# A change to a kernel

A Trainium2 kernel in Tile. Each change is traced through the code before it is run; then its result is given, and at the end why.

## The inputs

From the reference program:

~~~python
D_MODEL = 1024
BATCH = 1
SEQ = 512
DEPTH = 2
GRID_W = 64
CTX_LEN = 256
N_MIXERS = 4
D_FF = -(-8 * D_MODEL // (3 * 256)) * 256
DEEPNORM_ALPHA = (2 * DEPTH) ** 0.25
DEEPNORM_BETA = (8 * DEPTH) ** -0.25
LN_EPS = 1e-5
RMS_EPS = 1e-6
ROPE_BASE = 10000.0
CHUNK = 64
NEG_INF = -1e30
RET_HEADS = 4
RET_DK = D_MODEL // RET_HEADS
RET_DV = 2 * RET_DK
NA_HEADS = 16
NA_DH = D_MODEL // NA_HEADS
NA_WIN_ROWS = 8
NA_WIN_COLS = 16
NA_QBLOCK_W = 16
NA_BAND_W = NA_QBLOCK_W + NA_WIN_COLS
MLA_HEADS = 16
MLA_NOPE = 64
MLA_ROPE = 32
MLA_V = 64
MLA_Q_LORA = 512
MLA_KV_LORA = 256
MLA_QBLOCK = 128
HG_EXPAND = 128
HG_HEADS = D_MODEL // HG_EXPAND
HG_DI = D_MODEL // HG_HEADS
HG_FDIM = HG_HEADS * HG_EXPAND
DEPTH_2 = 1
HEAD_DIM = 64
SCALE = HEAD_DIM ** -0.5
NEG_INF_2 = -1e30
EPS = 1e-6
A_GROUPS = ((128, 1), (512, 4), (2048, 16))
A_HEADS_PER_GROUP = 4
A_HEADS = A_HEADS_PER_GROUP * len(A_GROUPS)
A_WIDTH = A_HEADS * HEAD_DIM
A_OUT = A_HEADS_PER_GROUP * HEAD_DIM
def setup_inputs(seed=0):
    out = dict(first_inputs(seed))
    for name, value in second_inputs(seed + 1).items():
        if name != "x":
            out[name + "_2"] = value
    return out
def setup_inputs(seed=0):
    import zlib
    import numpy as np
    out = dict(_drawn_inputs(seed))
    spreads = {}
    factors = {'ada_b': 4.115, 'na_rpb': 64.0, 'lru_ba_2': 46.386, 'lru_bx_2': 23.389}
    for name, (base, spread) in spreads.items():
        noise = np.random.default_rng([zlib.crc32(name.encode()), seed]).standard_normal(out[name].shape)
        drawn = base * np.exp(spread * noise) if base else spread * noise
        out[name] = jnp.asarray(drawn.astype(out[name].dtype))
    for name, factor in factors.items():
        out[name] = (out[name] * factor).astype(out[name].dtype)
    return out
~~~

## The kernel

This version passes the check below. Parts that the changes do not touch are left out, as marked.

~~~python
import math
from contextlib import ExitStack
import numpy as np
import concourse.bacc as bacc
import concourse.bass as bass
import concourse.tile as tile
from concourse import mybir
from concourse.bass_utils import run_bass_kernel_spmd
F32, F32R, I32 = mybir.dt.float32, mybir.dt.float32r, mybir.dt.int32
AF, ALU = mybir.ActivationFunctionType, mybir.AluOpType
AX = mybir.AxisListType.X
PSUM = bass.MemoryType.PSUM
ALPHA = float(np.float32(4 ** 0.25))
NEG = -1e30
NSLOT = 76
WB = 3
RB = 3
NF = 22
GROUP_BACK = (128, 512, 2048)
GROUP_DIL = (1, 4, 16)
class Nul:
    def __getattr__(self, n):
        return self
    def __call__(self, *a, **k):
        return self
    def __getitem__(self, k):
        return self
NUL = Nul()
class Acts:
    def __init__(self):
        self.lat, self.ctx = {}, {}
    def ap(self, k, hl, part, c0, c1):
        if part == "l":
            return self.lat[k, hl][:, c0:c1]
        o = (k % 2) * 256
        return self.ctx[k // 2, hl][:, o + c0:o + c1]
class Stream:
    def __init__(self, nc, pool, io, order):
        self.nc, self.pool, self.io, self.order = nc, pool, io, order
        self.rec = []
        self.d = self.e = self.f = self.p = 0
        self.raw, self.hl = {}, {}
    def src(self, i):
        name, j = self.order[i]
        return self.io["w_" + name][j]
    def load(self):
        t = self.pool.tile([128, 1024], F32, name="raw", tag="raw", bufs=RB)
        self.nc.sync.dma_start(t, self.src(self.d))
        self.raw[self.d] = t
        self.d += 1
    def pump(self):
        if self.order is None:
            return
        n = len(self.order)
        while self.d < n and self.d - self.e < RB:
            self.load()
        while self.e < n and self.e - self.f < WB:
            raw = self.raw.pop(self.e)
            h = self.pool.tile([128, 1024], F32R, name="wh", tag="wh", bufs=WB)
            l = self.pool.tile([128, 1024], F32R, name="wl", tag="wl", bufs=WB)
            self.nc.scalar.activation(h, raw, AF.Copy)
            self.nc.vector.tensor_tensor(l, raw, h, op=ALU.subtract)
            self.hl[self.e] = (h, l)
            self.e += 1
            if self.d < n:
                self.load()
    def get(self, name, j):
        if self.order is None:
            self.rec.append((name, j))
            return NUL, NUL
        assert self.order[self.p] == (name, j)
        if self.p not in self.hl:
            self.pump()
        self.p += 1
        return self.hl.pop(self.p - 1)
    def done(self, n=1):
        self.f += n
        self.pump()
def interleave(a, na, b, nb):
    ia = ib = 0
    da = db = False
    while not (da and db):
        if db or (not da and ia * nb <= ib * na):
            try:
                next(a)
                ia += 1
            except StopIteration:
                da = True
        else:
            try:
                next(b)
                ib += 1
            except StopIteration:
                db = True
def drain(g):
    for _ in g:
        pass
def body(nc, tc, io, sp, wp, pp, dp, order, stop=None, dbg=None):
    ws = Stream(nc, wp, io, order)
    PE, ACT, DVE, POOL = nc.tensor, nc.scalar, nc.vector, nc.gpsimd
    def S(dt=F32, name="s"):
        return sp.tile([128, 512], dt, name=name, tag="s", bufs=NSLOT)
    def big(name):
        return sp.tile([128, 1584], F32, name=name, tag="big", bufs=2)
    def bank():
        return pp.tile([128, 512], F32, name="bank", tag="bank", bufs=8)
    def small(shape, name, bufs=4, dt=F32):
        return sp.tile(shape, dt, name=name, tag="sm_" + name, bufs=bufs)
    def dump(name, ap):
        if dbg is not None and order is not None and name in dbg:
            nc.sync.dma_start(dbg[name], ap)
    hooks = []
    clock = [0]
    def after(n, fn):
        hooks.append((clock[0] + n, fn))
    def tick(n=1):
        clock[0] += n
        while True:
            due = [h for h in hooks if h[0] <= clock[0]]
            if not due:
                return
            hooks.remove(due[0])
            due[0][1]()
    def flush():
        while hooks:
            hooks.pop(0)[1]()
    background = []
    def bg(n=1):
        for _ in range(n):
            while background:
                try:
                    next(background[0])
                    break
                except StopIteration:
                    background.pop(0)
    ada_done = set()
    def bg_until(*keys):
        while not all(k in ada_done for k in keys):
            bg()
    def split_psum(src, hi, lo, scale=None):
        if scale is None:
            ACT.activation(hi, src, AF.Copy)
            DVE.tensor_tensor(lo, src, hi, op=ALU.subtract)
        else:
            ACT.activation(hi, src, AF.Copy, scale=scale)
            DVE.scalar_tensor_tensor(lo, src, scale, hi, op0=ALU.mult, op1=ALU.subtract)
    def split_sb(src, hi, lo, eng=None):
        ACT.activation(hi, src, AF.Copy)
        (eng or DVE).tensor_tensor(lo, src, hi, op=ALU.subtract)
    def rsqrt(out, v):
        g = small([128, 1], "rs_g", dt=I32)
        h = small([128, 1], "rs_h")
        t = small([128, 1], "rs_t")
        DVE.tensor_scalar(g, v.bitcast(I32), -0.5, float(0x5F3759DF), op0=ALU.mult, op1=ALU.add)
        DVE.tensor_scalar(h, v, -0.5, None, op0=ALU.mult)
        y = g.bitcast(F32)
        for it in range(3):
            DVE.tensor_tensor(t, y, y, op=ALU.mult)
            DVE.tensor_tensor(t, t, h, op=ALU.mult)
            DVE.scalar_tensor_tensor(out if it == 2 else y, t, 1.5, y, op0=ALU.add, op1=ALU.mult)
    def mm3(out, a, b, start, stop):
        PE.matmul(out, a[0], b[0], start=start, stop=False)
        PE.matmul(out, a[0], b[1], start=False, stop=False)
        PE.matmul(out, a[1], b[0], start=False, stop=stop)
    kp = sp
    ident = kp.tile([128, 128], F32, name="ident", tag="ident", bufs=1)
    nc.gpsimd.dma_start(ident, io["ident"])
    NCOL = io["cols"].shape[1] if order is not None else 1
    cols = kp.tile([128, NCOL], F32, name="cols", tag="cols", bufs=1)
    nc.gpsimd.dma_start(cols, io["cols"])
    cofs = COLS
    def col(name, j=0, n=1):
        return cols[:, cofs[name] + j:cofs[name] + j + n]
    ones = kp.tile([128, 128], F32, name="ones", tag="ones", bufs=1)
    DVE.memset(ones, 1.0)
    cond = kp.tile([128, 16], F32, name="cond", tag="cond", bufs=1)
    ACT.activation(cond, col("c", 0, 16), AF.Silu)
    mcol = [[[kp.tile([128, 8], F32, name=f"mc{l}{c}{p}", tag=f"mc{l}{c}{p}", bufs=1) for p in range(2)]
             for c in range(6)] for l in range(2)]
    gate_bc = {}
    def ada_start(chunk):
        rows = [S(name="rows") for _ in range(2)]
        for g in range(2):
            ps = bank()
            for kk in range(4):
                raw = wp.tile([128, 1024], F32, name="raw", tag="raw", bufs=RB)
                nc.sync.dma_start(raw, io["w_ada"][(chunk * 2 + g) * 4 + kk])
                for j in range(2):
                    k = 2 * kk + j
                    PE.matmul(ps[0:2, :], cond[:, 2 * k:2 * k + 2], raw[:, j * 512:j * 512 + 512],
                              start=(k == 0), stop=(k == 7))
            ACT.activation(rows[g][0:2, :], ps[0:2, :], AF.Copy)
        pc = bank()
        for k in range(8):
            PE.matmul(pc[:, 2 * k:2 * k + 2], rows[k // 4][0:2, (k % 4) * 128:(k % 4) * 128 + 128],
                      ident[0:2, 0:2], start=True, stop=True)
        for p in range(2):
            DVE.tensor_tensor(mcol[0][chunk][p], pc[:, p:16:2], col("ada_b", chunk * 8, 8), op=ALU.add)
    def ada_bg(l, chunk, parts):
        acc = {(p, g): None for p in range(parts) for g in range(2)}
        for g in range(2):
            for kk in range(4):
                for j in range(2):
                    k = 2 * kk + j
                    w = S(name="aw")
                    nc.sync.dma_start(w, io["w_ada"][((l * 6 + chunk) * 2 + g) * 4 + kk][:, j * 512:j * 512 + 512])
                    yield
                    for p in range(parts):
# ... lines 209 to 214 left out
        if chunk in (2, 5):
            for p in range(parts):
                gate_bc[l, chunk, p] = []
                for g in range(2):
                    ps = bank()
                    PE.matmul(ps, ones, acc[p, g], start=True, stop=True)
                    t = S(name="gbc")
                    src = io["ada_b"][l:l + 1, chunk * 1024 + g * 512:chunk * 1024 + g * 512 + 512]
                    nc.sync.dma_start(t, src.to_broadcast([128, 512]))
                    DVE.tensor_tensor(t, ps, t, op=ALU.add)
                    gate_bc[l, chunk, p].append(t)
                    yield
        else:
            for p in range(parts):
                pc = bank()
                for k in range(8):
                    PE.matmul(pc[:, k:k + 1], acc[p, k // 4][:, (k % 4) * 128:(k % 4) * 128 + 128],
                              ones[:, 0:1], start=True, stop=True)
                DVE.tensor_tensor(mcol[l][chunk][p], pc[:, 0:8], col("ada_b", l * 48 + chunk * 8, 8), op=ALU.add)
                yield
        ada_done.add((l, chunk))
    def out_banks(parts):
        return {p: bank() for p in parts}
    def t_mm(banks, w, act, ks, kts, cut=None, wk0=0):
        h, l = w
        for k in ks:
            wa = (h[:, (k - wk0) * 128:(k - wk0) * 128 + 128], l[:, (k - wk0) * 128:(k - wk0) * 128 + 128])
            for pi, (wi, xi) in enumerate(((0, 0), (0, 1), (1, 0))):
                for p, b in banks.items():
                    c0, c1 = (0, 256 if p == "c" else 512) if cut is None else cut
                    PE.matmul(b[:, c0:c1], wa[wi], act.ap(k, xi, p, c0, c1),
                              start=(k == kts[0] and pi == 0), stop=(k == kts[-1] and pi == 2))
    def t_gemm(name, j, act, parts, kt=8):
        w = ws.get(name, j)
        banks = out_banks(parts)
        t_mm(banks, w, act, range(kt), range(kt))
        return banks
    def t_gemm_first(keys, act, segs):
        wts = [ws.get(*k) for k in keys]
        parts = []
        for s in segs:
            if s[0] not in parts:
                parts.append(s[0])
        banks = [out_banks(parts) for _ in keys]
        for part, c0, c1, pre in segs:
            if pre is not None:
                pre()
            for b, w in zip(banks, wts):
# ... lines 263 to 265 left out
    def r_mm(out, act, k, part, t0, w, o, n, start, stop):
        mm3(out, [act.ap(k, i, part, t0, t0 + 128) for i in range(2)], [w[i][:, o:o + n] for i in range(2)],
            start, stop)
    def r_sweep(name, base, nslab, act, tiles, k0=0, tail=0, on_tile=None, banks=None, fill=None, first=0,
                pre=None, width=512):
        banks = [bank() for _ in tiles] if banks is None else banks
        kps = 1024 // width
        def part_mm(i, s, w):
            part, t0 = tiles[i]
            for kk in range(kps):
                k = kps * s + kk
                r_mm(banks[i][:, 0:width], act, k0 + k, part, t0, w, kk * width, width, k == 0, k == kps * nslab - 1)
        if first:
            wts = [ws.get(name, base + s) for s in range(first)]
            for i in range(len(tiles)):
# ... lines 281 to 304 left out
    def add_gated(R, i, half, b, gate):
        if gate is None:
            DVE.tensor_tensor(R[i][half], b, R[i][half], op=ALU.add)
        else:
            t = S(name="gt")
            DVE.tensor_tensor(t, b, gate[half], op=ALU.mult)
            POOL.tensor_tensor(R[i][half], t, R[i][half], op=ALU.add)
    stats = {}
    def ln_half(R, i, half):
        if half == 0:
            stats[i] = small([128, 2, 6], "bn", bufs=8)
        DVE.bn_stats(stats[i][:, half, :], R[i][half])
    def ln_rstd(i):
        mv = small([128, 2], "mv", bufs=8)
        DVE.bn_aggr(mv, stats[i])
        v = small([128, 1], "lnv", bufs=8)
        DVE.tensor_scalar(v, mv[:, 1:2], 1e-5, None, op0=ALU.add)
        rstd = small([128, 1], "rstd", bufs=8)
        rsqrt(rstd, v)
        return mv, rstd
    def ln_norm(R, i):
        mv, rstd = ln_rstd(i)
        for half in range(2):
            DVE.tensor_scalar(R[i][half], R[i][half], mv[:, 0:1], rstd, op0=ALU.subtract, op1=ALU.mult)
    def rms_rows(R, i, n=1024):
        ss = small([128, 2], "ss", bufs=8)
        for half in range(2):
            j = S(name="sq")
            ACT.activation(j, R[i][half], AF.Square, accum_out=ss[:, half:half + 1])
        v = small([128, 1], "rv", bufs=8)
        DVE.tensor_tensor(v, ss[:, 0:1], ss[:, 1:2], op=ALU.add)
        DVE.tensor_scalar(v, v, 1.0 / n, 1e-6, op0=ALU.mult, op1=ALU.add)
        rstd = small([128, 1], "rstd", bufs=8)
        rsqrt(rstd, v)
        return rstd
    def to_T(rows, part, c0, act, G, Bc):
        for kb in range(4):
# ... lines 342 to 360 left out
            else:
                for kk in range(2):
# ... lines 363 to 369 left out
                    POOL.tensor_tensor(lo, src, hi, op=ALU.subtract)
    def bcast_row(src, scale):
        out = []
        for half in range(2):
            t = S(name="bc")
            nc.sync.dma_start(t, src[:, half * 512:half * 512 + 512].to_broadcast([128, 512]))
            if scale is not None:
                ACT.activation(t, t, AF.Copy, scale=scale)
            out.append(t)
        return out
    def affine_rows(R, i, ga, ba):
        for half in range(2):
            POOL.tensor_tensor(R[i][half], R[i][half], ga[half], op=ALU.mult)
            POOL.tensor_tensor(R[i][half], R[i][half], ba[half], op=ALU.add)
    def coef(l, ci_sc, ci_sh, p, g=None, b=None):
        G = small([128, 8], "cG", bufs=6)
        Bc = small([128, 8], "cB", bufs=6)
        DVE.tensor_scalar(G, mcol[l][ci_sc][p], 1.0, None, op0=ALU.add)
        if g is None:
            return G, mcol[l][ci_sh][p]
        DVE.tensor_tensor(Bc, G, b, op=ALU.mult)
        DVE.tensor_tensor(Bc, Bc, mcol[l][ci_sh][p], op=ALU.add)
        DVE.tensor_tensor(G, G, g, op=ALU.mult)
        return G, Bc
# ... lines 394 to 400 left out
    U = big("U")
# ... lines 402 to 405 left out
    lg = kp.tile([128, 32], F32, name="lg", tag="lg", bufs=1)
# ... lines 407 to 431 left out
    ygd = [dp.tile([6, 128, 512], F32, name=f"ygd{h}", tag=f"ygd{h}") for h in range(3)]
    def rope(b1, b2, dst):
        t = [S(name="rp") for _ in range(4)]
        DVE.tensor_tensor(t[0], b1, cosT, op=ALU.mult)
        DVE.tensor_tensor(t[1], b2, sinT, op=ALU.mult)
        DVE.tensor_tensor(t[2], b1, sinT, op=ALU.mult)
        DVE.tensor_tensor(t[3], b2, cosT, op=ALU.mult)
        POOL.tensor_tensor(t[0], t[0], t[1], op=ALU.subtract)
        POOL.tensor_tensor(t[2], t[2], t[3], op=ALU.add)
        for j in range(2):
            for hl in range(2):
                dst.lat[j, hl] = S(F32R, "qk")
            split_sb(t[2 * j], dst.lat[j, 0], dst.lat[j, 1], POOL)
# ... lines 445 to 462 left out
    def ret_v(h):
        banks = r_sweep("ret_v", h * 4, 4, aT, TL0, fill=bg)
        V = []
        for i in range(6):
            hi, lo = S(F32R, "v"), S(F32R, "v")
            split_psum(banks[i], hi, lo)
            V.append((hi, lo))
        ws.done()
        return V
    def ret_g(h):
        banks = r_sweep("ret_g", h * 4, 4, aT, TL0, fill=bg)
        out = []
        for i in range(6):
            t = S(name="g")
            ACT.activation(t, banks[i], AF.Silu)
            out.append(t)
        ws.done()
        return out
    def ret_strip(h):
# ... lines 482 to 499 left out
        ACT.activation(st, st, AF.Copy, scale=0.0625)
        return st
    def perm(ap):
        return ap.rearrange("p (r n c) -> p n r c", r=8, n=4)
    def ret_s(q, k, st):
        A = Acts()
# ... lines 506 to 531 left out
    def ret_av(A, V, g, h, sink):
        for i, (part, t0) in enumerate(TL0):
# ... lines 534 to 549 left out
            bg()
    def yg_sink(h, done):
        stage = {}
        def sink(i, part, t0, yg):
# ... lines 554 to 571 left out
    def yg_spill(h):
        def done(stage):
            for f in range(4):
                nc.gpsimd.dma_start(ygd[h][f], stage["l"][f])
            for j in range(2):
                nc.gpsimd.dma_start(ygd[h][4 + j], stage["c"][j])
        return done
    def yg_final(h, stage):
        for f in range(4):
            ygT.lat[4 * h + f, 0], ygT.lat[4 * h + f, 1] = S(F32R, "yT"), S(F32R, "yT")
            split_sb(stage["l"][f], ygT.lat[4 * h + f, 0], ygT.lat[4 * h + f, 1], POOL if f % 2 else DVE)
        for j in range(2):
            ygT.ctx[2 * h + j, 0], ygT.ctx[2 * h + j, 1] = S(F32R, "yT"), S(F32R, "yT")
            split_sb(stage["c"][j], ygT.ctx[2 * h + j, 0], ygT.ctx[2 * h + j, 1])
    def yg_reload(h):
        stage = {"l": [S(name="ygl") for _ in range(4)], "c": [S(name="ygc") for _ in range(2)]}
        for f in range(4):
            nc.sync.dma_start(stage["l"][f], ygd[h][f])
        for j in range(2):
            nc.sync.dma_start(stage["c"][j], ygd[h][4 + j])
        yg_final(h, stage)
    for h in range(4):
        q, k = ret_qk(h)
        st = ret_strip(h)
        V = ret_v(h)
        A = ret_s(q, k, st)
# ... lines 598 to 604 left out
    R = []
    for i in range(6):
        R.append([S(name="R") for _ in range(2)])
        for half in range(2):
            nc.sync.dma_start(R[i][half], io["xr"][i][:, half * 512:half * 512 + 512])
            ACT.activation(R[i][half], R[i][half], AF.Copy, scale=ALPHA)
    def bound(sweep0, sweep1, R, tiles, gates, chain, segs_T, early=True):
        n = len(tiles)
        banks = sweep0()
# ... lines 614 to 618 left out
        def on_tile(i):
            add_gated(R, i, 1, banks1[i], gates[i])
            if early:
                ln_half(R, i, 1)
            chain(i)
            if i >= 2 and i % 2 == 0:
                segs_T(i // 2 - 1)
        banks1 = [None] * n
        sweep1(on_tile, banks1)
    def lazy_banks(store, n):
        for i in range(n):
            store[i] = bank()
        return store
    bg_until((0, 2), (0, 3), (0, 4))
    gates = [gate_bc[0, 2, 1]] * 2 + [gate_bc[0, 2, 0]] * 4
    GF = [coef(0, 4, 3, p, col("ln_g", 0, 8), col("ln_b", 0, 8)) for p in range(2)]
    uT = Acts()
    def segs0(act, GB):
        def T(pair):
            if pair == 0:
                to_T([R[0], R[1]], "c", 0, act, *GB[1])
            else:
                to_T([R[2 * pair], R[2 * pair + 1]], "l", 256 * (pair - 1), act, *GB[0])
        return T
# ... lines 643 to 649 left out
    def ffn1_evac(bg_, bu, fT, j, j0):
# ... lines 651 to 662 left out
        if "c" in bg_:
            DVE.tensor_tensor(tc_[:, 0:256], bu["c"][:, 0:256], tc_[:, 0:256], op=ALU.mult)
            split_sb(tc_[:, 0:256], fT.ap(jj, 0, "c", 0, 256), fT.ap(jj, 1, "c", 0, 256), POOL)
    def ffn1(name, act, parts, j0, j1, first=None):
        fT = Acts()
        for j in range(j0, j1):
# ... lines 669 to 682 left out
    def affine_later(R, idx, ga, ba, then=None):
        for n, i in enumerate(idx):
            def f(i=i):
                affine_rows(R, i, ga, ba)
                if then is not None:
                    then(i)
            after(2 * n + 3, f)
# ... lines 690 to 697 left out
    first = [("c", 0, 256, None), ("l", 0, 256, lambda: T0(2)), ("l", 256, 512, None)]
    for ci, (j0, j1) in enumerate(chunks):
# ... lines 700 to 707 left out
        else:
            bg_until((1, 0), (1, 1))
            GF = [coef(1, 1, 0, p, col("ln_g", 8, 8), col("ln_b", 8, 8)) for p in range(2)]
# ... lines 711 to 718 left out
    h0d = dp.tile([512, 1024], F32, name="h0d", tag="h0d")
    def h0_store(i):
        n = i - 2
        for half in range(2):
            for r in range(8):
                nc.gpsimd.dma_start(h0d[r * 64 + n * 16:r * 64 + n * 16 + 16, half * 512:half * 512 + 512],
                                    R[i][half][r * 16:r * 16 + 16])
    affine_later(R, range(2, 6), ga, ba, h0_store)
    vd = dp.tile([6, 128, 1024], F32, name="vd", tag="vd")
    msk = big("msk")
    nc.sync.dma_start(msk[:, 0:896], io["na_mask"])
    def na_v(half):
        pre = {2: lambda: T1(2)} if half == 0 else {}
        banks = r_sweep("na_v", half * 4, 4, aT, TL0, first=2 if half == 0 else 0, pre=pre, fill=bg)
        for i in range(6):
            t = S(name="vs")
            ACT.activation(t, banks[i], AF.Copy)
            nc.gpsimd.dma_start(vd[i][:, half * 512:half * 512 + 512], t)
        ws.done()
    HT = {}
    def q_stack(ps, scale, qa, qb, ql):
        for q, p0 in ((qa, 0), (qb, 64)):
            for o in (0, 64):
                ACT.activation(q[o:o + 64], ps[p0:p0 + 64], AF.Copy, scale=scale)
            DVE.scalar_tensor_tensor(ql[p0:p0 + 64], ps[p0:p0 + 64], scale, q[p0:p0 + 64], op0=ALU.mult,
                                     op1=ALU.subtract)
    def k_stack(ps, p0, kt):
        ACT.activation(kt[p0:p0 + 64], ps[p0:p0 + 64], AF.Copy)
        DVE.tensor_tensor(kt[64 - p0:128 - p0], ps[p0:p0 + 64], kt[p0:p0 + 64], op=ALU.subtract)
    def na_proj(p):
# ... lines 749 to 753 left out
        A, B = {"o": 0}, {"o": 64}
# ... lines 755 to 759 left out
        raw, rawc = S(name="vr"), S(name="vr")
# ... lines 761 to 790 left out
    def qk_mm(out, H, q0, kt, c0, c1):
        o = H["o"]
        PE.matmul(out, H["q"][:, q0:q0 + 128], kt[:, c0:c1], start=True, stop=False)
        PE.matmul(out, H["ql"][o:o + 64, q0:q0 + 128], kt[o:o + 64, c0:c1], start=False, stop=True)
    KB = ((0, 2), (0, 3), (1, 4), (2, 4))
    def na_bias(h):
        raw = S(name="br")
        nc.sync.dma_start(raw[:, 0:384], io["rpb"][h])
        bm = [S(name="bm"), S(name="bm")]
        v = [bm[0][:, 0:256], bm[1][:, 0:384], bm[1][:, 0:384], bm[0][:, 256:512]]
        POOL.tensor_tensor(v[0], raw[:, 128:384], msk[:, 0:256], op=ALU.add)
        POOL.tensor_tensor(v[1], raw[:, 0:384], msk[:, 256:640], op=ALU.add)
        POOL.tensor_tensor(v[3], raw[:, 0:256], msk[:, 640:896], op=ALU.add)
        return v
    def na_scores(h):
        H = HT[h]
# ... lines 807 to 836 left out
    def na_trans(h):
        H = HT[h]
        H["pt"] = []
        for j in range(6):
# ... lines 841 to 849 left out
            N = 128 * len(ns)
# ... lines 851 to 857 left out
    OT = {}
    def pv(b, H, n0=None):
        for j, (hi, lo, c0, N) in enumerate(H["pt"]):
            v = H["vc"][:, j] if j < 2 else H["v"][:, j - 2]
            PE.matmul(b[:, c0:c0 + N], v, hi, start=(j == 0), stop=False)
            PE.matmul(b[:, c0:c0 + N], v, lo, start=False, stop=(j == 5))
    def na_out(h):
        H = HT.pop(h)
# ... lines 866 to 872 left out
        p0 = (h % 2) * 64
# ... lines 874 to 877 left out
    od = dp.tile([8, 128, 512], F32, name="od", tag="od")
    def na_attn(p):
        for h in (2 * p, 2 * p + 1):
            if h < 16:
                na_scores(h)
                yield
            if h > 0:
                na_trans(h - 1)
                yield
                na_out(h - 1)
                yield
            if h == 16:
                return
# ... lines 891 to 901 left out
    def load_oT(p):
        for hl in range(2):
            oT.lat[p, hl] = S(F32R, "oT2")
        if p in OT:
            t = OT.pop(p)
        else:
            t = S(name="or")
            nc.sync.dma_start(t, od[p])
        split_sb(t, oT.lat[p, 0], oT.lat[p, 1])
# ... lines 911 to 915 left out
    R = []
    for i in range(4):
        R.append([S(name="R") for _ in range(2)])
# ... lines 919 to 921 left out
    GF = coef(1, 4, 3, 0, col("ln_g", 16, 8), col("ln_b", 16, 8))
    uT = Acts()
    def seg1(act, G, B, rows):
        def T(pair):
            to_T([rows[2 * pair], rows[2 * pair + 1]], "l", 256 * pair, act, G, B)
        return T
# ... lines 928 to 936 left out
    first = [("l", 0, 256, None), ("l", 256, 512, lambda: T2(1))]
# ... lines 938 to 940 left out
    X = {}
    def chain_h(i):
        mv, rstd = ln_rstd(i)
        for half in range(2):
            DVE.scalar_tensor_tensor(R[i][half], R[i][half], mv[:, 0:1], ga[half], op0=ALU.subtract, op1=ALU.mult)
            DVE.scalar_tensor_tensor(R[i][half], R[i][half], rstd, ba[half], op0=ALU.mult, op1=ALU.add)
        chain_x(i)
    def chain_x(i):
        rs = rms_rows(R, i)
        X[i] = [S(name="X") for _ in range(2)]
        for half in range(2):
            DVE.tensor_scalar(X[i][half], R[i][half], rs, None, op0=ALU.mult)
# ... lines 953 to 958 left out
    h1d = dp.tile([4, 2, 128, 512], F32, name="h1d", tag="h1d")
# ... lines 960 to 962 left out
    frd = dp.tile([20, 640], F32, name="frd", tag="frd")
    frx = dp.tile([20, 128, 640], F32, name="frx", tag="frx")
    def bias_rows():
        tab, hot = S(name="tab"), [S(name="hot") for _ in range(2)]
        nc.gpsimd.dma_start(tab[0:36, 0:20], io["rel_tab"])
        for g in range(2):
            nc.gpsimd.dma_start(hot[g][0:36, 0:320], io["rel_hot"][:, g * 320:g * 320 + 320])
        for g in range(2):
            b = bank()
            PE.matmul(b[0:20, 0:320], tab[0:36, 0:20], hot[g][0:36, 0:320], start=True, stop=True)
            t = S(name="fr")
            ACT.activation(t[0:20, 0:320], b[0:20, 0:320], AF.Copy)
            nc.gpsimd.dma_start(frd[:, g * 320:g * 320 + 320], t[0:20, 0:320])
        nc.gpsimd.dma_start(frx, frd[:, None, :].to_broadcast([20, 128, 640]))
    def strips(heads):
        t = big("strips")
        if order is not None:
            for i, h in enumerate(heads):
                f = frx[h]
                nc.gpsimd.dma_start(t[:, i * 512:i * 512 + 512],
                                    bass.AP(tensor=f.tensor, offset=f.offset + 127, ap=[[639, 128], [1, 512]]))
        return [t[:, i * 512:i * 512 + 512] for i in range(len(heads))]
    VT = {}
    def v_proj(name, base, nslab, heads, width=512, first=0, pre=None):
        banks = r_sweep(name, base, nslab, hT, TL1, first=first, pre=pre, width=width, fill=bg)
        for i in range(4):
            for g in range(width // 256):
                t = S(F32R, "vt")
                t4 = t.rearrange("p (h x c) -> p h x c", h=4, x=2)
                src = banks[i][:, g * 256:g * 256 + 256].rearrange("p (h c) -> p h c", h=4)
                ACT.activation(t4[:, :, 0, :], src, AF.Copy)
                DVE.tensor_tensor(t4[:, :, 1, :], src, t4[:, :, 0, :], op=ALU.subtract)
                for hh in range(4):
                    VT[heads[g * 4 + hh], i] = t[:, hh * 128:hh * 128 + 128]
        ws.done()
    def b2_proj(qn, kn, t, heads):
# ... lines 999 to 1003 left out
        A, B = {"o": 0}, {"o": 64}
# ... lines 1005 to 1020 left out
    class Soft:
        def __init__(self, heads, st):
            self.heads, self.st = heads, st
            n = len(heads)
            self.n = n
            self.mx, self.nm = small([128, 12], "mx2"), small([128, 4], "nm2")
            self.den = small([128, 12], "den2")
            self.rd = small([128, 4], "rd2")
            self.s = {}
            self.pt = {}
# ... lines 1031 to 1059 left out
        def trans(self, g):
            out = []
            for j in range(4):
# ... lines 1063 to 1065 left out
                N = 128 * (4 - j)
# ... lines 1067 to 1075 left out
        def pv(self, g):
            if g == 0:
                self.o = bank()
            for j, (hi, lo) in enumerate(self.pt.pop(g)):
                v = VT[self.heads[g], j]
                PE.matmul(self.o[:, j * 128:512], v, hi, start=(g == 0 and j == 0), stop=False)
                PE.matmul(self.o[:, j * 128:512], v, lo, start=False, stop=(g == self.n - 1 and j == 3))
        def out(self, dst):
            t = S(name="ot")
            ACT.activation(t[0:64], self.o[64:128], AF.Copy)
            DVE.tensor_tensor(dst, self.o[0:64], t[0:64], op=ALU.add)
    def out_pair(store, j, sf, act):
        if j % 2 == 0:
            store[j // 2] = S(name="oP")
        t = store[j // 2]
        sf.out(t[(j % 2) * 64:(j % 2) * 64 + 64])
        if j % 2 == 1:
            act.lat[j // 2, 0], act.lat[j // 2, 1] = S(F32R, "oT2"), S(F32R, "oT2")
            split_sb(t, act.lat[j // 2, 0], act.lat[j // 2, 1])
# ... lines 1095 to 1114 left out
    CST = {}
# ... lines 1116 to 1134 left out
    def chain(*gs):
        for g in gs:
            yield from g
    def gen(fn, *a, **k):
        fn(*a, **k)
        yield
    def heads_a(t):
        return [2 * t, 2 * t + 1]
    def proj_a(t):
        return b2_proj("b2_qa", "b2_ka", t, heads_a(t))
    def proj_c(t):
        return b2_proj("b2_qc", "b2_kc", t, [12 + 2 * t, 13 + 2 * t])
# ... lines 1147 to 1154 left out
    def vc_gen():
        v_proj("b2_vc", 0, 4, list(range(12, 20)))
        yield
# ... lines 1158 to 1174 left out
    LC = {}
    def lru_prep():
# ... lines 1177 to 1180 left out
        c = kp.tile([128, 48], F32, name="lruc", tag="lruc", bufs=1)
        lam = col("lam", 0, 4)
        m, e, s1, s2, pl = (c[:, 4 * i:4 * i + 4] for i in range(5))
        DVE.tensor_scalar(m, lam, -1.0, 0.0, op0=ALU.mult, op1=ALU.max)
        DVE.tensor_scalar(e, lam, -1.0, None, op0=ALU.mult)
        DVE.tensor_tensor(e, e, lam, op=ALU.min)
        ACT.activation(e, e, AF.Exp)
        DVE.tensor_scalar(s1, e, 2.0, None, op0=ALU.add)
        DVE.reciprocal(s1, s1)
# ... lines 1190 to 1201 left out
    def lru():
# ... lines 1203 to 1205 left out
        for f in range(4):
# ... lines 1207 to 1213 left out
            yield
            ba, bx = bank(), bank()
            PE.matmul(ba, LC["wa"][:, f * 128:f * 128 + 128], t, start=True, stop=True)
            PE.matmul(bx, LC["wx"][:, f * 128:f * 128 + 128], t, start=True, stop=True)
            w[f], ti[f] = S(name="lw"), S(name="li")
            ACT.activation(w[f], ba, AF.Tanh, bias=LC["ba"][:, f:f + 1], scale=0.5)
            ACT.activation(ti[f], bx, AF.Tanh, bias=LC["bx"][:, f:f + 1], scale=0.5)
            ACT.activation(w[f], w[f], AF.Tanh, bias=LC["sp2"][:, f:f + 1], scale=LC["sp2"][:, f:f + 1])
            yield
            DVE.scalar_tensor_tensor(ti[f], ti[f], 1.0, t, op0=ALU.add, op1=ALU.mult)
# ... lines 1224 to 1245 left out
        ada_done.add("lru")
    background.append(lru())
    mT = Acts()
    R = []
    for grp in range(2):
        ms = range(4 * grp, 4 * grp + 4)
        th = {}
        for m in ms:
            for x in range(3):
                b = t_gemm("b2_gt", x * 8 + m, hT, ("l",))
                th[m, x] = S(name="th")
                ACT.activation(th[m, x], b["l"], AF.Tanh, scale=0.5)
                ws.done()
                tick()
                bg(2)
        if grp == 0:
            bg_until("lru")
            for i in range(4):
                R.append([S(name="R") for _ in range(2)])
                for half in range(2):
                    nc.sync.dma_start(R[i][half], h1d[i, half])
        w = ws.get("pa", grp)
        for m in ms:
            b = bank()
            o = (m % 4) * 256
            t_mm({"l": b}, (w[0][:, o:o + 256], w[1][:, o:o + 256]), oa, range(2), range(2))
            DVE.scalar_tensor_tensor(th[m, 0], th[m, 0], 1.0, b, op0=ALU.add, op1=ALU.mult)
        ws.done()
        for m in ms:
            w = ws.get("pbc", m)
            bb, bc = bank(), bank()
            t_mm({"l": bb}, w, ob, range(4), range(4))
            DVE.scalar_tensor_tensor(th[m, 1], th[m, 1], 1.0, bb, op0=ALU.add, op1=ALU.mult)
# ... lines 1279 to 1282 left out
            mT.lat[m, 0], mT.lat[m, 1] = S(F32R, "mT"), S(F32R, "mT")
            ACT.activation(mT.lat[m, 0], th[m, 0], AF.Copy, scale=0.5)
            DVE.scalar_tensor_tensor(mT.lat[m, 1], th[m, 0], 0.5, mT.lat[m, 0], op0=ALU.mult, op1=ALU.subtract)
            ws.done()
            tick()
        dump("mg" + str(grp), th[4 * grp, 0])
# ... lines 1289 to 1292 left out
    none4 = [None] * 4
    bound(lambda: r_sweep("b2_out", 0, 4, mT, TL1),
          lambda f, st: r_sweep("b2_out", 4, 4, mT, TL1, tail=2, on_tile=f, banks=lazy_banks(st, 4)),
          R, TL1, none4, chain_x, T4, early=False)
    del mT
    first = [("l", 0, 256, None), ("l", 256, 512, lambda: T4(1))]
    dump("x2", R[0][0])
    fT = ffn1("b2_gu", uT, ("l",), 0, NF, first)
    gfin = bcast_row(io["g_final"], None)
    def finish(i):
        rs = rms_rows(R, i)
        for half in range(2):
            t = S(name="fin")
            DVE.scalar_tensor_tensor(t, R[i][half], rs, gfin[half], op0=ALU.mult, op1=ALU.mult)
            nc.sync.dma_start(io["out"][i * 128:i * 128 + 128, half * 512:half * 512 + 512], t)
    bound(lambda: r_sweep("b2_dn", 0, 11, fT, TL1),
          lambda f, st: r_sweep("b2_dn", 11, 11, fT, TL1, tail=2, on_tile=f, banks=lazy_banks(st, 4)),
          R, TL1, none4, finish, lambda p: None, early=False)
    return ws.rec
COLS = {}
def _layout(inp):
# ... lines 1314 to 1317 left out
    io = {"xT": allx.T.reshape(8, 128, 768), "xr": allx.reshape(6, 128, 1024)}
    def pack_t(w):
        K, M = w.shape
        return w.reshape(K // 128, 128, M // 128, 128).transpose(2, 1, 0, 3).reshape(M // 128, 128, K)
    def pack_r(w):
        K, N = w.shape
        return w.reshape(K // 256, 2, 128, N // 512, 512).transpose(3, 0, 2, 1, 4).reshape(-1, 128, 1024)
# ... lines 1325 to 1334 left out
    def add(name, a):
        nonlocal pos
        COLS[name] = pos
        pos += a.shape[1]
        cols.append(a)
    def cv(v):
        return v.reshape(-1, 128).T
    w = inp["na_w_qkv"]
    io["w_na_q"], io["w_na_k"], io["w_na_v"] = pack_t(w[:, :1024]), pack_t(w[:, 1024:2048]), pack_r(w[:, 2048:])
    io["w_na_out"] = pack_r(inp["na_w_out"])
    rp = np.zeros((16, 15, 64), f)
    rp[:, :, 16:47] = inp["na_rpb"]
    r, ci = np.arange(8), np.arange(16)
# ... lines 1348 to 1363 left out
    for n, a in (("lru_wa", inp["lru_wa_2"][0]), ("lru_wx", inp["lru_wx_2"][0])):
        d = np.zeros((4, 2, 64, 2, 64), f)
        for i in range(2):
            d[:, i, :, i, :] = a.reshape(4, 2, 64, 64)[:, i]
        io[n] = d.reshape(4, 128, 128).transpose(1, 0, 2).reshape(128, 512)
    sel = np.zeros((4, 20), f)
    for h in range(20):
        sel[h // 4 if h < 12 else 3, h] = 1
# ... lines 1372 to 1390 left out
    io.update(_consts())
    return {k: np.ascontiguousarray(v) for k, v in io.items()}
def _consts():
    f = np.float32
    out = {"ident": np.eye(128, dtype=f)}
    p = np.arange(128)
    u_lat = np.arange(560)[None] - 48 - ((p // 16) * 64 + p % 16)[:, None]
    u_ctx = np.arange(384)[None] - 128 - p[:, None]
    w_ctx = np.arange(640)[None] - 128 - p[:, None]
    out["utab"] = np.concatenate([u_lat, u_ctx, w_ctx], 1).astype(f)
    t = np.arange(512)
    inv = (f(10000.0) ** (-np.arange(64, dtype=f) / f(64))).astype(f)
    ang = np.concatenate([(t // 64).astype(f)[:, None] * inv, (t % 64).astype(f)[:, None] * inv], -1).astype(f)
    tp = t.reshape(8, 4, 16).transpose(1, 0, 2).ravel()
    out["rope"] = np.stack([np.cos(ang)[tp].T, np.sin(ang)[tp].T]).astype(f)
    c = np.arange(64)
    ws_ = np.clip(c - 8, 0, 48)
    ok = (c[None] >= ws_[:, None]) & (c[None] < ws_[:, None] + 16)
    m = np.where(ok, f(0), f(NEG)).astype(f)
    parts = []
    for n, k0, k1 in ((0, 0, 2), (1, 0, 3), (3, 2, 4)):
        t = m[n * 16:n * 16 + 16, k0 * 16:k1 * 16].reshape(1, 16, k1 - k0, 1, 16)
        parts.append(np.broadcast_to(t, (8, 16, k1 - k0, 8, 16)).reshape(128, -1))
    d = 511 - np.arange(640)
    dd = np.maximum(d, 0)
    big = 16 + (np.log(np.maximum(dd, 1).astype(f) / f(16)) / f(math.log(2048 / 16)) * f(16)).astype(np.int32)
    bk = np.where(dd < 16, dd, np.minimum(big, 31))
    hot = np.zeros((36, 640), f)
    hot[bk, np.arange(640)] = d >= 0
    for g in range(4):
        bad = d < 0
        if g < 3:
            bad = bad | (d > GROUP_BACK[g]) | (d % GROUP_DIL[g] != 0)
        hot[32 + g] = np.where(bad, f(NEG), f(0))
    out["rel_hot"] = hot
    out["na_mask"] = np.concatenate(parts, 1)
    return out
def build(nc, arrays, dbg=None, outs=(), **kw):
    io = {n: nc.dram_tensor(n, a.shape, mybir.dt.from_np(a.dtype), kind="ExternalInput").ap()
          for n, a in arrays.items()}
    for n, shape in outs:
        io[n] = nc.dram_tensor(n, shape, F32, kind="ExternalOutput").ap()
    order = body(NUL, NUL, NUL, NUL, NUL, NUL, NUL, None, **kw)
    with tile.TileContext(nc) as tc, ExitStack() as es:
        sp = es.enter_context(tc.tile_pool(name="sb", bufs=1))
        wp = es.enter_context(tc.tile_pool(name="wt", bufs=1))
        pp = es.enter_context(tc.tile_pool(name="ps", bufs=1, space=PSUM))
        dp = es.enter_context(tc.tile_pool(name="dr", bufs=1, space=bass.MemoryType.DRAM))
        es.enter_context(tc.manual_schedule())
        body(nc, tc, io, sp, wp, pp, dp, order, dbg={n: io[n] for n, _ in outs}, **kw)
def kernel(**inputs):
    arrays = _layout({n: np.asarray(a) for n, a in inputs.items()})
    nc = bacc.Bacc("TRN2", target_bir_lowering=False, num_devices=1)
    build(nc, arrays, outs=[("out", (512, 1024))])
    r = run_bass_kernel_spmd(nc, [arrays], core_ids=[0])
    return r.results[0]["out"].reshape(1, 512, 1024)
~~~

## The check

Each version is built for the chip and then run in the instruction-level simulator with its race detector on. The run must end, and the outputs must be finite and agree with the reference within bounds. A version can fail by a data race, a semaphore race, a deadlock, NaN or inf, wrong values, a read of memory that it has not written, or a refusal by the build. The simulator fills memory that was never written with NaN and refuses most reads of bytes that still belong to an earlier tile. Tile gives a tile its slot at its first write; tiles of one tag take their slots in the order in which the code first writes them, while other ready work may be reordered; a deadlock over slots is found when the kernel is built. The race detector takes semaphore waits and drains, with what follows from them, as order. Queue order serves between TensorE's matmuls and transposes, except in the row-tile case below; on another engine it does not order a compute instruction's write after an earlier compute instruction's read, whatever the distance. It also counts as data races, when nothing orders them, two engines on one PSUM bank and 32-partition quadrant, reads included; two matmuls from different row tiles of one tiling mode into one bank and quadrant; and two Pool instructions in which different Q7 cores both read or both write the same 16 partitions, the cores being counted from each operand's start partition. A wait on an engine's compute instruction covers its earlier compute instructions. Most reads of SBUF or PSUM bytes last written under another tensor's name are refused, padding included.

## Change 1, to the kernel above

~~~diff
--- before.py
+++ after.py
@@ -8,16 +8,285 @@
 from concourse.bass_utils import run_bass_kernel_spmd
 F32, F32R, I32 = mybir.dt.float32, mybir.dt.float32r, mybir.dt.int32
 AF, ALU = mybir.ActivationFunctionType, mybir.AluOpType
+NOSYNC = mybir.DependencyInfo(mybir.DependencyClass.NoSync, mybir.DependencyReason.DATA)
 AX = mybir.AxisListType.X
 PSUM = bass.MemoryType.PSUM
 ALPHA = float(np.float32(4 ** 0.25))
 NEG = -1e30
+DEBUG = True
 NSLOT = 76
 WB = 3
 RB = 3
 NF = 22
 GROUP_BACK = (128, 512, 2048)
 GROUP_DIL = (1, 4, 16)
+class Eng:
+    def __init__(self, rec, name, obj):
+        self.rec, self.name, self.obj = rec, name, obj
+    def __getattr__(self, meth):
+        fn = getattr(self.obj, meth)
+        def call(*a, **k):
+            self.rec.add(self.name, meth, fn, a, k)
+        return call
+class Pools:
+    def __init__(self, rec, pool):
+        self.rec, self.pool = rec, pool
+    def tile(self, shape, dtype, name, tag, bufs=1):
+        t = self.pool.tile(shape, dtype, name=name, tag=tag, bufs=bufs)
+        self.rec.tiles[t.tensor.name] = (tag, bufs)
+        return t
+class Recorder:
+    WINDOW = 2500
+    SETS = {"Silu": ("silu",), "Exp": ("exp",), "Tanh": ("exp", "silu", "gelu"), "Sqrt": ("sqrt",),
+            "Gelu_apprx_tanh": ("gelu",)}
+    def __init__(self, nc):
+        self.nc = nc
+        self.ops, self.tiles, self.hist, self.first = [], {}, {}, {}
+        self.bias = 0
+        self.fin = {}
+        for n in ("tensor", "vector", "scalar", "gpsimd", "sync"):
+            setattr(self, n, Eng(self, n, getattr(nc, n)))
+    @staticmethod
+    def region(ap):
+        dims = ap.ap
+        ext = sum((c - 1) * abs(s) for s, c in dims[1:]) + 1
+        if ap.space == bass.MemoryType.DRAM:
+            s, c = dims[0]
+            return (0, 1, ap.offset, ap.offset + (c - 1) * abs(s) + ext)
+        pitch, n = dims[0]
+        p0, f0 = divmod(ap.offset, pitch)
+        if ap.space == PSUM:
+            return (0, 128, 0, 512)
+        return (p0, p0 + n, f0, f0 + ext)
+    def add(self, eng, meth, fn, a, k):
+        i = len(self.ops)
+        outs = [a[0]] + [v for n, v in k.items() if n == "accum_out"]
+        ins = [v for v in a[1:] if isinstance(v, bass.AP)]
+        ins += [v for n, v in k.items() if n != "accum_out" and isinstance(v, bass.AP)]
+        preds, names = set(), []
+        for w, aps in ((False, ins), (True, outs)):
+            for ap in aps:
+                n = ap.tensor.name
+                if n not in self.tiles:
+                    continue
+                r = self.region(ap)
+                names.append(n)
+                if n not in self.hist:
+                    self.hist[n], self.first[n] = [], i
+                elif self.first[n] != i:
+                    preds.add(self.first[n])
+                h = self.hist[n]
+                keep = []
+                for e in h:
+                    j, we, q = e
+                    hit = (w or we) and q[0] < r[1] and r[0] < q[1] and q[2] < r[3] and r[2] < q[3]
+                    if hit and j != i:
+                        preds.add(j)
+                    if not (w and hit and r[0] <= q[0] and q[1] <= r[1] and r[2] <= q[2] and q[3] <= r[3]):
+                        keep.append(e)
+                keep.append((i, w, r))
+                self.hist[n] = keep
+        self.ops.append((eng, meth, fn, a, k, preds, list(dict.fromkeys(names)), i + self.bias))
+    def cost(self, op):
+        eng, meth, _, a, k = op[:5]
+        out = a[0]
+        n = 1
+        for _, c in out.ap[1:]:
+            n *= c
+        ps = any(isinstance(v, bass.AP) and v.space == PSUM for v in a)
+        if meth == "dma_start":
+            b = 4 * n * out.ap[0][1]
+            return (60.0 if eng == "sync" else 1040.0), b / 360.0
+        if eng == "tensor":
+            m = a[2] if meth == "matmul" else a[1]
+            f = 4 if meth == "matmul" and m.dtype == F32 else 1
+            return max(n, 256) * f / 2.4 + 1, 0
+        if eng == "scalar":
+            src = a[1]
+            n = 1
+            for _, c in src.ap[1:]:
+                n *= c
+            ptr = sum(isinstance(k.get(x), bass.AP) for x in ("bias", "scale"))
+            return n / 1.2 + (145 if ps else 94) + 93 * ptr, 0
+        if eng == "gpsimd":
+            return n * 2.3 + 70, 0
+        if meth in ("reduce_max", "tensor_reduce", "bn_stats"):
+            n = 1
+            for _, c in a[1].ap[1:]:
+                n *= c
+        fast = meth in ("tensor_scalar", "tensor_copy", "memset") and not ps
+        return n / (1.92 if fast else 0.96) + 69, 0
+    def issue(self, tc):
+        import heapq
+        ops = self.ops
+        N = len(ops)
+        nsucc = [[] for _ in range(N)]
+        npred = [0] * N
+        for i, op in enumerate(ops):
+            npred[i] = len(op[5])
+            for j in op[5]:
+                nsucc[j].append(i)
+        first, last, left = {}, {}, {}
+        allocs = [[] for _ in range(N)]
+        for i, op in enumerate(ops):
+            for n in op[6]:
+                if n not in first:
+                    first[n] = i
+                    allocs[i].append(n)
+                last[n] = i
+                left[n] = left.get(n, 0) + 1
+        self.total = dict(left)
+        cap = {}
+        level = {}
+        for n, (tag, bufs) in self.tiles.items():
+            if n in first:
+                cap[tag] = bufs
+                level.setdefault(tag, np.zeros(N + 1, np.int32))
+        for n in first:
+            t = self.tiles[n][0]
+            level[t][first[n]] += 1
+            level[t][last[n] + 1] -= 1
+        for t in level:
+            level[t] = np.cumsum(level[t])
+        used = {t: 0 for t in cap}
+        waiting = {t: [] for t in cap}
+        done = [False] * N
+        ready_t = [0.0] * N
+        engs = ("tensor", "vector", "scalar", "gpsimd", "sync")
+        ready = {e: [] for e in engs}
+        free = {e: 0.0 for e in engs}
+        dma_free = 0.0
+        front = 0
+        beyond = []
+        events = []
+        seq = 0
+        aset = None
+        start = [0.0] * N
+        def push(t, kind, x):
+            nonlocal seq
+            heapq.heappush(events, (t, seq, kind, x))
+            seq += 1
+        def arrive(i):
+            if i >= front + self.WINDOW:
+                heapq.heappush(beyond, i)
+            else:
+                heapq.heappush(ready[ops[i][0]], (ops[i][7], i))
+        for i in range(N):
+            if npred[i] == 0:
+                push(0.0, "r", i)
+        now = 0.0
+        nd = 0
+        while nd < N:
+            progressed = True
+            while events and events[0][0] <= now:
+                t, _, kind, x = heapq.heappop(events)
+                if kind == "r":
+                    arrive(x)
+                elif kind == "f":
+                    tag = self.tiles[x][0]
+                    used[tag] -= 1
+                    for i in waiting[tag]:
+                        arrive(i)
+                    waiting[tag] = []
+            while progressed:
+                progressed = False
+                for e in engs:
+                    if free[e] > now or not ready[e]:
+                        continue
+                    held = None
+                    while ready[e]:
+                        pr, i = heapq.heappop(ready[e])
+                        ok = True
+                        for n in allocs[i]:
+                            t = self.tiles[n][0]
+                            need = sum(self.tiles[m][0] == t for m in allocs[i])
+                            if used[t] + need > cap[t] or (
+                                    i > front and level[t][front:i].max() + need > cap[t]):
+                                ok = False
+                                waiting[t].append(i)
+                                break
+                        if ok:
+                            held = i
+                            break
+                    if held is None:
+                        continue
+                    i = held
+                    op = ops[i]
+                    for n in allocs[i]:
+                        t = self.tiles[n][0]
+                        used[t] += 1
+                        level[t][front:i] += 1
+                    hold, xfer = self.cost(op)
+                    if e == "scalar" and op[1] == "activation":
+                        s = self.SETS.get(op[3][2].name)
+                        if s is not None and aset not in s:
+                            aset = s[0]
+                            hold += 1283
+                    start[i] = now
+                    end = now + hold
+                    free[e] = end
+                    if op[1] == "dma_start":
+                        b = max(now + (1100 if e == "sync" else 1700), dma_free)
+                        dma_free = b + xfer
+                        fin = dma_free + (900 if e == "sync" else 1500)
+                    else:
+                        fin = end
+                    push(end, "w", e)
+                    done[i] = True
+                    nd += 1
+                    for j in nsucc[i]:
+                        npred[j] -= 1
+                        ready_t[j] = max(ready_t[j], fin + (60 if ops[j][0] != e else 0))
+                        if npred[j] == 0:
+                            push(max(ready_t[j], now), "r", j)
+                    for n in op[6]:
+                        left[n] -= 1
+                        self.fin[n] = max(self.fin.get(n, 0.0), fin)
+                        if left[n] == 0:
+                            push(self.fin[n] + 60, "f", n)
+                    moved = False
+                    while front < N and done[front]:
+                        front += 1
+                        moved = True
+                    if moved:
+                        while beyond and beyond[0] < front + self.WINDOW:
+                            j = heapq.heappop(beyond)
+                            heapq.heappush(ready[ops[j][0]], (ops[j][7], j))
+                        for t in waiting:
+                            if waiting[t]:
+                                for j in waiting[t]:
+                                    heapq.heappush(ready[ops[j][0]], (ops[j][7], j))
+                                waiting[t] = []
+                    progressed = True
+            if nd < N:
+                now = events[0][0]
+        self.estimate = max(free.values())
+        if DEBUG:
+            od = sorted(range(N), key=lambda i: (start[i], i))
+            live = {t: 0 for t in cap}
+            peak = dict(live)
+            cnt = {}
+            for i in od:
+                for n in allocs[i]:
+                    t = self.tiles[n][0]
+                    live[t] += 1
+                    peak[t] = max(peak[t], live[t])
+                for n in ops[i][6]:
+                    cnt[n] = cnt.get(n, 0) + 1
+                    if cnt[n] == sum(1 for o in () ) + self.total[n]:
+                        live[self.tiles[n][0]] -= 1
+            print({t: (peak[t], cap[t]) for t in peak if peak[t] > cap[t] or t in ('s', 'bank')}, live['s'], self.estimate)
+        newest = {}
+        for i in sorted(range(N), key=lambda i: (start[i], i)):
+            _, _, fn, a, k = ops[i][:5]
+            ins = fn(*a, **k).ins
+            before = set()
+            for q in [ins.engine] + [self.tiles[n][0] for n in allocs[i]]:
+                if q in newest:
+                    before.add(newest[q])
+                newest[q] = ins.name
+            for b in before:
+                tc.add_manual_dep(ins, b, NOSYNC, reason="issue order")
 class Nul:
     def __getattr__(self, n):
         return self
@@ -1436,8 +1705,10 @@
         wp = es.enter_context(tc.tile_pool(name="wt", bufs=1))
         pp = es.enter_context(tc.tile_pool(name="ps", bufs=1, space=PSUM))
         dp = es.enter_context(tc.tile_pool(name="dr", bufs=1, space=bass.MemoryType.DRAM))
-        es.enter_context(tc.manual_schedule())
-        body(nc, tc, io, sp, wp, pp, dp, order, dbg={n: io[n] for n, _ in outs}, **kw)
+        rec = Recorder(nc)
+        body(rec, tc, io, *(Pools(rec, p) for p in (sp, wp, pp, dp)), order, dbg={n: io[n] for n, _ in outs}, **kw)
+        rec.issue(tc)
+        return rec
 def kernel(**inputs):
     arrays = _layout({n: np.asarray(a) for n, a in inputs.items()})
     nc = bacc.Bacc("TRN2", target_bir_lowering=False, num_devices=1)
~~~

### Trace

**1. Hunks in order.**
- Header: adds `NOSYNC` and `DEBUG`. No memory is touched.
- `Eng`, `Pools`: engine calls are stored instead of issued. `Pools.tile` still makes the tile and stores `(tag, bufs)` under its tensor name.
- `Recorder.region/add`: builds predecessor sets from tile histories.
- `Recorder.cost/issue`: simulates time, sorts ops by start, replays them and adds NoSync edges along each engine and each tag.
- `build`: drops `manual_schedule()`, records `body`, then calls `rec.issue(tc)`. Shapes, bufs (76 `s`, 8 `bank`, 2 `big`, 3 `raw/wh/wl`) and operands are unchanged.

**2. Does the recorder see every operand?** `outs = [a[0]]` plus `accum_out`, and `ins` is every AP in `a[1:]` and the other keywords. `matmul(out, a[0], b[0], start=..)` gives two ins. `activation(w[f], ba, AF.Tanh, bias=..., scale=...)` gives three. `rms_rows` passes `accum_out=ss[:, ...]`, which is recorded as a write. `bn_stats(stats[i][:, half, :], ...)` and `memset(ones, 1.0)` put the output first. Every printed call has this form. External tensors are skipped: inputs are only read, and `out` is written in disjoint blocks.

**3. Can a region be too small?** For SBUF, `pitch, n = dims[0]` and `divmod(ap.offset, pitch)` give the partition and column. For `t[64:128]` of a [128,512] tile, offset 32768 gives p0=64, f0=0, so the region is (64,128,0,512). `ss[:, 1:2]` has pitch 2 and region (0,128,1,2). `pc[:, p:16:2]` is in PSUM and becomes the whole bank. In `frd[:, None, :].to_broadcast`, step 0 adds nothing: ext is 640 and the end is 19·640+640=12800, the whole tensor. The `strips` source starts at f.offset+127 and ends at +127+127·639+512=81792 from the start of `frx[h]`, inside its 81920. A negative step would be misplaced, but no printed AP has one. `bitcast` keeps 4-byte elements.

**4. Does pruning lose a hazard?** An entry leaves `keep` only if the new op is a write that hits it and covers it, and `preds.add(j)` has then been done unless j is i itself. A later op that touches the old range also overlaps the new write, so it depends on i and through it on j. The DRAM ranges of `h0d` overstate the bytes: 15·1024+512 elements for each 16-row store. A false cover only adds order. An in-place op such as `DVE.tensor_tensor(t, t, h)` enters its read and then replaces it by its own write. No hazard is lost.

**5. PSUM accumulation.** The Trainium skill's PSUM page states that `first_mm` clears the `has_written` bits of a whole bank for the quadrants written, so two groups in one bank and quadrant that both use `first_mm` must not interleave. `pc[:, 2*k:2*k+2]` opens a group per k in one bank. With `return (0, 128, 0, 512)` every two writes of one bank tile hit each other, so k=0, 1, ..., 7 keep their order, and `mm3` keeps its three. Different bank tiles may swap on TensorE, which is harmless because each group clears its own bank. Readers follow the last matmul by the same whole-bank rule.

**6. Is the start-sorted order a legal one?** A successor becomes ready at `ready_t[j] >= fin`, and `fin >= now + hold` with hold at least 60 for a sync DMA, and positive for every other op. A successor therefore always has a strictly later start. One engine cannot start twice at one time, because `free[e] = end`. The replay calls `fn` in that order, so Tile tracks its dependencies over a sequence that computes the same values.

**7. Can the timing simulation run out of events?** First trip: front=0, with all ops lacking predecessors pushed at 0. When op i > front wants a slot, `level[t][front:i].max() + need > cap[t]` must be false; on success `level[t][front:i] += 1` reserves it. For tag `s`, if the maximum between front and i is 75, one more is taken, giving 76; at 76 the op goes to `waiting`. Program-order liveness fits in the caps of the passing version, and the invariant keeps it so. The front op is tested only on `used + need`. If the slots are full there, at least one belongs to a tile awaiting an `f` event, which is in the heap. When front moves, `waiting` is returned to `ready`, and `beyond` admits ops below front+2500. At the end nd=N and the loop stops before `events[0]`. There is always an event.

**8. Can the real slot allocator deadlock?** `used` falls only at `self.fin[n] + 60`, after every access to the tile has started, so the sorted list never holds more than cap tiles of a tag. The replay chains `newest[ins.engine]` and `newest[tag]`. Consider the earliest unscheduled op in the list. Its data predecessors and chain predecessors are scheduled, and no later tile of its tag has been taken, since first writes of a tag are chained. So a slot is free or will be released by ops already scheduled. This includes `rms_rows`, where `j` and `ss` may allocate in one op under two tags. All edges point backwards in the list, so there is no cycle. The argument order `(ins, b, ...)` must make `ins` wait for the older `b`; the other direction would make no sense of passing `b` by name.

**9. Can a NoSync edge weaken a real one?** In `rsqrt`, `t = y*y` followed by `t = t*h` are often neighbours on VectorE, so `b` may be the RAW producer. The VectorE page warns that such a pair needs a semaphore. The edge is an addition for order, while Tile's own tracking records the RAW dependency at the `fn` call. Nothing printed removes that. How the builder joins two edges on one pair is not printed, so this stays a residual risk.

**10. Engine conflicts after reordering.** ScalarE and VectorE reading one bank, as in `q_stack`, are serialized by Tile's tracking in whatever order arises. The printed POOL computes cover all 128 partitions from partition 0, so Q7 core shares coincide. Row-tile pairs of `qk_mm` (rows at o=0 and o=64) share a bank only if a caller such as `na_scores` places them so. Those lines are left out, and the order within a bank is kept.

**11. Other Python details.** `op[3][2].name` reads the function, which is positional in every printed activation. `self.total` is set before the DEBUG block, `sum(1 for o in ())` is 0, and `live['s']` exists. The first `body` call still uses `NUL`, so no recorder runs there. `Pools.tile` defaults to bufs=1, which the `dp.tile` calls need. No printed line uses the return of an engine call, which is now None. The left-out parts (`lru`, `na_proj`, `to_T` and others) are not judged.

**12. Weighing.** Operands, tile sizes and data dependencies remain; only the order changes. The riskiest new access is an out-of-order first write that takes one of the 76 `s` slots. It is closed by `level[t][front:i].max() + need > cap[t]` together with the tag chain in `newest`. The joining of NoSync edges with data edges comes second. The forecast is that the version passes.

Verdict before the run: it passes the check (chance of passing: 77 in 100).

### Result

The version passed the check.

## Why change 1 passed

A near version deadlocked:

~~~text
DeadlockException: Deadlock detected!
Tile kt_1972 (needed by I-13892, InstActivation from kernel.py::278) is waiting for a slot of tag 's' of pool 'sb' (bufs=76); all of that tag's slots are held by acc_1940, act_1807, act_1808, act_1811, act_1812, act_1815, act_1816, act_1819, act_1820, act_1837, act_1838, act_1839, act_1840, act_1843, act_1844, act_1845, act_1846, act_1849, act_1850, act_1851, act_1852, act_1855, act_1856, act_1857, act_1858, aw_2710, aw_2712, aw_2713, aw_2714, aw_2715, aw_2716, aw_2717, bm_1979, bm_1980, bm_1997, bm_1998, bm_2052, bm_2053, bm_2088, bm_2143, bm_2179, bm_2234, bm_2270, bm_2325, bm_2361, bm_2416, [cut]
[cut]
~~~

From that version to this one:

~~~diff
--- before.py
+++ after.py
@@ -42,5 +42,5 @@
     def __init__(self, nc):
         self.nc = nc
-        self.ops, self.tiles, self.hist = [], {}, {}
+        self.ops, self.tiles, self.hist, self.first = [], {}, {}, {}
         self.bias = 0
         self.fin = {}
@@ -72,5 +72,9 @@
                 r = self.region(ap)
                 names.append(n)
-                h = self.hist.setdefault(n, [])
+                if n not in self.hist:
+                    self.hist[n], self.first[n] = [], i
+                elif self.first[n] != i:
+                    preds.add(self.first[n])
+                h = self.hist[n]
                 keep = []
                 for e in h:
~~~

`issue` charges a tile's slot to the op that comes first in recorded order: `allocs[i].append(n)`. The capacity test and the tag chain in `newest` look only at that op. Tile gives the slot at the first write actually issued, so the two must be the same op.

Region tests alone do not ensure that. In `na_bias`, `v[0]` writes `bm[0][:, 0:256]` and `v[3]` writes `bm[0][:, 256:512]`. The regions are disjoint, so no predecessor links them. If the `v[0]` op is refused and put in `waiting[t]`, the `v[3]` op has no allocs, skips the test and is replayed first. It takes a real slot that `used`, `level` and the chain do not count.

`elif self.first[n] != i: preds.add(self.first[n])` makes every later access follow the op that carries the allocation. Count, chain and Tile's own allocation then agree, and the capacity test holds.

The near version has only `self.hist.setdefault(n, [])`. Its build stopped with `kt_1972` waiting while other tiles held all 76 slots of tag `s`, several `bm` tiles among them. That is what uncounted early allocation would produce. Which tile took its slot early is not named; a `bm` tile is likely. The deciding rule comes from the code together with Tile's slot rule as the check states it.

On a chip. No chip run of this version is shown, and a pass in the simulator leaves that open.

The trace in hindsight. The forecast was right. Step 8 decided it, with the reservation argument of step 7, but it took "first writes of a tag are chained" as given. The chain in `newest`, and the count with it, sit on the real first writes only because `preds.add(self.first[n])` keeps the op with the allocs first; the trace never quotes that line or tests two disjoint writes of one tile of tag `s`. Step 12 closes the riskiest access with the level test and the chain, leaving out this third condition.

One sentence of step 2 is false, without effect on the verdict: the quoted `activation(w[f], ba, AF.Tanh, ...)` has `scale=0.5`, so it gives two ins, `ba` and the bias; three belong to the later call on `w[f]`, whose scale is `LC["sp2"]`. The other recounted numbers hold: 12800, 81792 within 81920, and 75 plus one giving 76.

The pass settles step 9's doubt about joining edges, and step 8's about edge direction, for this build and simulator only. Step 10 left `na_scores` open because its lines are left out.

To carry over. When a recorder reorders ops and counts tile slots at the first recorded access, check that every other access of the tile, disjoint writes included, depends on that op, since Tile gives the slot at the first write issued.
